# A change to a kernel

A Trainium2 kernel in raw Bass. Each change is traced through the code before it is run; then its result is given, and at the end why.

## The inputs

From the reference program:

~~~python
D_MODEL = 1024
BATCH = 1
SEQ = 128
DEPTH = 1
DEC_BATCH = 1
DEC_SEQ = 1024
PAST_LEN = 128
GRID_W = 64
H_A = 8
DK_A = 128
DV_A = 128
D_QK = H_A * DK_A
D_VA = H_A * DV_A
CHUNK = 64
CONV_K = 4
CONV_PAD_L = 2
D_B = 1024
NB_B = 8
BW_B = D_B // NB_B
LRU_C = 8.0
EPS = 1e-6
OFF_QKV = 2 * D_QK + D_VA
OFF_ZA = OFF_QKV + D_VA
OFF_XB = OFF_ZA + D_B
OFF_ZB = OFF_XB + D_B
IN_COLS = OFF_ZB + 4 * H_A
kernel_name = 'hybrid_gdn_rglru_prefix_diffusion_step'
~~~

The reference program's inputs, by name, type and shape:

~~~text
x_prompt: float32 [1, 128, 1024]
x_sample: float32 [1, 1024, 1024]
state_a_fwd: float32 [1, 1, 8, 128, 128]
state_a_bwd: float32 [1, 1, 8, 128, 128]
state_b_fwd: float32 [1, 1, 1024]
state_b_bwd: float32 [1, 1, 1024]
c: float32 [1, 1024]
c_ctx: float32 [1024]
norm_w: float32 [1, 1024]
w_mod: float32 [1, 1024, 3072]
b_mod: float32 [1, 3072]
w_in: float32 [1, 1024, 6176]
conv_a_w: float32 [1, 4, 3072]
conv_a_b: float32 [1, 3072]
a_log_fwd: float32 [1, 8]
dt_bias_fwd: float32 [1, 8]
a_log_bwd: float32 [1, 8]
dt_bias_bwd: float32 [1, 8]
onorm_a_w: float32 [1, 128]
conv_b_w: float32 [1, 4, 1024]
conv_b_b: float32 [1, 1024]
lru_wa_fwd: float32 [1, 8, 128, 128]
lru_ba_fwd: float32 [1, 1024]
lru_wx_fwd: float32 [1, 8, 128, 128]
lru_bx_fwd: float32 [1, 1024]
lru_lambda_fwd: float32 [1, 1024]
lru_wa_bwd: float32 [1, 8, 128, 128]
lru_ba_bwd: float32 [1, 1024]
lru_wx_bwd: float32 [1, 8, 128, 128]
lru_bx_bwd: float32 [1, 1024]
lru_lambda_bwd: float32 [1, 1024]
w_proj_a: float32 [1, 1024, 1024]
w_proj_b: float32 [1, 1024, 1024]
w_gate: float32 [1, 1024, 2048]
b_gate: float32 [1, 2048]
w_out: float32 [1, 1024, 1024]
final_norm_w: float32 [1024]
~~~

## The kernel

This version passes the check below. Parts that the changes do not touch are left out, as marked.

~~~python
from contextlib import ExitStack
import concourse.bass as bass
import numpy as np
from concourse import mybir
F32 = mybir.dt.float32
F32R = mybir.dt.float32r
ALU = mybir.AluOpType
ACT = mybir.ActivationFunctionType
AX = mybir.AxisListType
P = 128
D = 1024
KT = D // P
# ... lines 13 to 17 left out
NG = NT // TG
GW = TG * P
DIRS = 2
# ... lines 21 to 24 left out
TAPS, PAD_L = 4, 2
GAP = TAPS - 1
# ... lines 27 to 70 left out
def split_product(pe, out, hi, lo, rhi, rlo, k, last, stop=True):
    pe.matmul(out, hi, rhi, start=(k == 0), stop=False)
    pe.matmul(out, hi, rlo, start=False, stop=False)
    return pe.matmul(out, lo, rhi, start=False, stop=(last and stop))
# ... lines 75 to 84 left out
def front_stage(nc, R, A, oa, rows, decay_rows, gate_rows):
    with ExitStack() as ctx:
# ... lines 87 to 139 left out
        dtb, alog, ea = (sb(n, [P, DIRS, H]) for n in ("dt_bias", "a_log", "exp_a_log"))
        lu, lw, ll, lr = (sb(n, [P, DIRS * H]) for n in ("lam_u", "lam_w", "lam_l", "lam_r"))
        state = sb("d_state", [P, DIRS, P])
        state0 = sb("d_state0", [P, DIRS, P])
        vnu = sb("d_vnu", [P, DIRS, P])
        vk = sb("d_vk", [P, DIRS, P])
        vn = sb("d_vn", [P, DIRS, P])
        ssk = sb("d_ssk", [P, NT])
        ssk4 = sb("d_ssk4", [P, NT])
        rinv = sb("d_rinv", [P, NT])
        root = sb("d_root", [P, NT])
        ncol = sb("d_nc", [P, DIRS, NT])
        nrest = sb("d_nc_rest", [P, DIRS, NT])
        ssq = sb("d_ssq", [P, 2, NT])
        sso = sb("d_sso", [P, NT])
        osum = sb("d_osum", [P, NT])
        ro = sb("d_ro", [P, NT])
        half = sb("d_half", [P, 2, NT])
        bank = [ctx.enter_context(nc.psum_tensor(f"db{i}", [P, 512], F32)) for i in range(8)]
        kacc = kq[:, 0:NT, :]
        cc = kq[:, NT:NI, :].rearrange("p t c -> p (t c)")
        batch = qg[:, :, :, :].rearrange("p d t c -> p (d t c)")
        amat, xmat, tmp = batch[:, 0:BB], batch[:, BB:2 * BB], batch[:, 2 * BB:2 * BB + 2 * P]
        row = (rows[:, 0, :], rows[:, 1, :], row2[:, :])
        row_of = lambda h, c: row[2 if h == H - 1 and c == 3 else (h + (2, 0, 1, 2)[c]) % 3]
        spans = lambda g: ((PAD_L, 0, CTX), (PAD_L + LAT0, CTX, GW)) if g == 0 else ((PAD_L + GAP + g * GW, 0, GW),)
        NF = NG + 1
        vinv = lambda d, t: (w1, w2)[d][:, d * NT + t, :]
        einv = lambda d, t: (w2, w1)[d][:, d * NT + t, :]
        rc = (slice(0, 3 * B), slice(B, P))
        S = {n: sem("d_" + n) for n in (
            "w_in", "w_hi", "w_lo",  "proj_mm", "proj_out", "clear", "taps", "tap0", "silu_t", "silu", "sq_q", "ssq_mm", "ssq",
            "kt", "ssk", "kn", "ssk4", "nc", "root", "kk", "u", "bf", "bb", "bin", "uz", "x_set", "sol", "t1", "t2",
            "w1d", "w1p", "w2c", "w2p", "w_lod", "tz", "vt_mm", "vt", "kq_mm", "kqt", "mt", "mt_out", "it", "it_out", "eg_in",
            "qg", "gr_in", "dsel", "dexp", "st_in", "p1", "vnu", "p2", "vk", "vn", "p3", "st", "st0", "st_store", "ov",
            "consts_in", "rows_in", "small_in", "rows_zero", "c_in", "c_t", "c_done", "sil_c_t", "silu_c", "ident_in", "wm0", "wm1",
            "wm2", "wm3", "x0", "x1", "x2", "rows_t", "par_done", "mod_k", "mod_row", "mod_t", "mod", "x_sq", "x_ms", "x_rstd", "x_n", "x_t",
            "x_e", "wg_hi", "wg_lo", "h_f", "h_hi", "h_lo", "g_mm", "g_row", "g_t", "g_copy", "act_exp", "dve_w", "act_ln",
            "act_th", "gates_raw", "beta", "cum_mm", "cum_exp", "dec_t", "dec_copy", "dec_out", "gl_in0", "gl_in1", "gl_in2", "gl_mm",
            "gl_copy", "gl_bias", "gl_row", "gl_out", "o0", "osq", "osum", "ro", "kacc", "z_t", "z2", "ot", "fin", "oa_store", "own")}
        ctx.callback(nc.all_engine_barrier)
        ctx.callback(lambda: nc.clear_and_free_semaphores(sems))
        block = ctx.enter_context(nc.Block())
        w_in = A["w_in"][0].rearrange("(k p) n -> p k n", p=P)
        conv_a = A["conv_a_w"][0].rearrange("a (r p) -> (a r) p", p=P)
        row1 = lambda name: A[name][0].rearrange("(r p) -> r p", p=P)
        bcast = lambda name: A[name].broadcast_to([P, H])
        sources = [
            (0, 0, conv_a, 96), (0, 96, row1("conv_a_b"), 24), (0, 120, row1("norm_w"), KT),
            (1, 0, A["conv_b_w"][0].rearrange("a (r p) -> (a r) p", p=P), 32), (1, 32, row1("conv_b_b"), 8),
            (1, 40, row1("lru_ba_fwd"), 8), (1, 48, row1("lru_bx_fwd"), 8),
            (1, 56, row1("lru_ba_bwd"), 8), (1, 64, row1("lru_bx_bwd"), 8),
            (1, 72, row1("lru_lambda_fwd"), 8), (1, 80, row1("lru_lambda_bwd"), 8),
            (1, 88, row1("b_gate"), 16), (1, 104, row1("onorm_a_w"), 1),
            (2, 0, A["c_ctx"].rearrange("(r p) -> r p", p=P), 8), (2, 8, row1("c"), 8),
            (2, 16, A["state_b_fwd"][0, 0].rearrange("(r p) -> r p", p=P), 8),
            (2, 24, A["state_b_bwd"][0, 0].rearrange("(r p) -> r p", p=P), 8),
            (2, 32, row1("b_mod")[0:2 * KT, :], 2 * KT),
        ]
        small = [(dtb[:, 0, :], bcast("dt_bias_fwd")), (dtb[:, 1, :], bcast("dt_bias_bwd")),
                 (alog[:, 0, :], bcast("a_log_fwd")), (alog[:, 1, :], bcast("a_log_bwd")),
                 (wg, A["w_in"][0, :, 6 * D:6 * D + 4 * H].rearrange("(k p) n -> p k n", p=P))]
        consts = [(tri, A["consts"][:, 0:M_ID * P]), (ones_, A["consts"][:, M_ONE * P:NM * P])]
        NW, NX = 4, 3
        B_SHIFT, B_SCALE = PC + 32, PC + 40
        order = lambda h, s: 3 * h + ((0, 2, 1)[s] if h == 0 else s)
        QKV = (1, 2, 0)
        PRE, PERW = 3, 4
        NBLK = PRE + PERW * (H - 1) + 3
        STEPS = NT
        block_of = lambda h, c: PRE + PERW * h + (c if h < H - 1 or c < 2 else 2)
        column_of = [D, 0, 2 * D]
        for h_ in range(H):
            column_of += ([c * D + (h_ + 1) * P for c in QKV] if h_ < H - 1 else [4 * D, 5 * D]) + [3 * D + h_ * P]
        def low_done(eng, j):
            h, c = divmod(j - PRE, PERW)
            if j < PRE or c < 2 or j == 0:
                eng.wait_ge(S["w_lo"], j + 1 if j < PRE else PRE + 2 * h + c + 1)
            else:
                eng.wait_ge(S["w_lod"], 2 * h + c - 1)
# ... lines 220 to 228 stand in the diff
                if j:
                    low_done(sp, j - 1)
                sp.dma_start(wst[:, :, :], w_in[:, :, column_of[j]:column_of[j] + P]).then_inc(S["w_in"], 16)
            def decay_in(h):
                for d in range(DIRS):
                    src = decay_rows[GR_NEGCUM * DIRS + d, h * NT:(h + 1) * NT, :].rearrange("t p -> (t p)").unsqueeze(0)
                    sp.dma_start(dt[:, d * NT:(d + 1) * NT, :].rearrange("p t c -> p (t c)"),
                                 src.broadcast_to([P, NT * P])).then_inc(S["gr_in"], 16)
            def state_in(h):
                if h:
                    sp.wait_ge(S["ov"], h * STEPS * DIRS)
                for d, name in enumerate(("state_a_fwd", "state_a_bwd")):
                    sp.dma_start(state[:, d, :], A[name][0, 0, h]).then_inc(S["st_in"], 16)
            def store_branch(h):
                sp.wait_ge(S["fin"], (h + 1) * NF)
                sp.dma_start(oa[h * P:(h + 1) * P, :], cc).then_inc(S["oa_store"], 16)
            def x_load(t):
                src = A["x_prompt"][0] if t == 0 else A["x_sample"][0, (t - 1) * P:t * P, :]
                if t >= NX:
                    sp.wait_ge(S["x_n"], t - NX + 1)
                sp.dma_start(x[t % NX], src).then_inc(S[f"x{t % NX}"], 16)
            def mod_load(n):
                if n >= NW:
                    sp.wait_ge(S["mod_k"], n - NW + 1)
                sp.dma_start(wmod[n % NW], A["w_mod"][0, n // 2 * P:(n // 2 + 1) * P, n % 2 * D:(n % 2 + 1) * D]
                             ).then_inc(S[f"wm{n % NW}"], 16)
            for a, src in enumerate((A["c_ctx"], A["c"][0])):
                sp.dma_start(crow[a * KT:(a + 1) * KT, :], src.rearrange("(k p) -> k p", p=P)).then_inc(S["c_in"], 16)
            x_load(0)
            x_load(1)
            sp.wait_ge(S["rows_zero"], 1)
            for t in range(NT):
                if t < KT:
                    mod_load(2 * t)
                    mod_load(2 * t + 1)
                if t + 2 < NT:
                    x_load(t + 2)
                if t in (1, 2):
                    for c, r, src, n in sources[(t - 1) * 9:t * 9]:
                        sp.dma_start(rows_in_[r:r + n, c, :], src).then_inc(S["rows_in"], 16)
                elif t == 3:
                    for dst, src in small:
                        sp.dma_start(dst, src).then_inc(S["small_in"], 16)
                elif t == 4:
                    load(0)
                elif t == 5:
                    for dst, src in consts:
                        sp.dma_start(dst, src).then_inc(S["consts_in"], 16)
                elif t == 7:
                    load(1)
            load(2)
            load(3)
            sp.wait_ge(S["dec_copy"], 1)
            sp.dma_start(decay_rows.rearrange("a r p -> r a p"), dec_rows).then_inc(S["dec_out"], 16)
            sp.wait_ge(S["dec_out"], 16)
            decay_in(0)
            def gate_rows_in(ks):
                for k in ks:
                    if k == 0:
                        sp.wait_ge(S["taps"], 3 * H)
                    elif k == 1:
                        sp.wait_ge(S["vt_mm"], H * NG)
                    elif k == 2:
                        sp.wait_ge(S["z2"], H - 1)
                    else:
                        sp.wait_ge(S["gl_mm"], k - NL + 1)
                    sp.dma_start(wlast[k % NL], A["w_mod"][0, k * P:(k + 1) * P, 2 * D:3 * D]
                                 ).then_inc(S[f"gl_in{k % NL}"], 16)
            for h in range(H):
                last = h == H - 1
                state_in(h)
                load(block_of(h, 1))
                if not last:
                    load(block_of(h, 2))
                if last:
                    gate_rows_in((0, 1))
                    load(block_of(h, 3))
                    gate_rows_in((2,))
                    store_branch(h - 1)
                    gate_rows_in(range(3, KT))
# ... lines 309 to 315 left out
                if not last:
                    sp.wait_ge(S["kqt"], (h + 1) * NG * DIRS)
# ... lines 318 to 325 left out
                if not last:
# ... lines 327 to 338 left out
        def _(pool):
# ... lines 340 to 386 left out
            for h in range(H):
                last = h == H - 1
# ... lines 389 to 416 left out
                if not last:
# ... lines 418 to 424 left out
        def _(act):
# ... lines 426 to 467 left out
            def first_tap(h, s):
# ... lines 469 to 473 left out
                elif s == 1:
                    act.wait_ge(S["vt_mm"], h * NG)
                elif s == 2:
# ... lines 477 to 479 left out
            def silu_tanh(h, s):
                act.wait_ge(S["taps"], order(h, s) + 1)
                if order(h, s):
                    act.wait_ge(S["silu"], order(h, s))
# ... lines 484 to 487 left out
            def square_q(h):
                act.wait_ge(S["silu"], order(h, 2) + 1)
# ... lines 490 to 579 left out
            for h in range(H):
                last = h == H - 1
# ... lines 582 to 618 left out
                if not last:
# ... lines 620 to 623 left out
                if not last:
# ... lines 625 to 634 left out
                def rows_out(d):
                    for g in range(NG):
                        n = d * NG + g
                        act.wait_ge(S["mt"], h * 2 * NG + n + 1)
                        act.activation(umat[:, d * NT + TG * g:d * NT + TG * (g + 1), rc[d]],
                                       mt_bank(n)[:, 0:TG * 3 * B].rearrange("p (t c) -> p t c", c=3 * B), ACT.Copy
                                       ).then_inc(S["mt_out"], 1)
# ... lines 642 to 646 left out
                def back_out(level, d):
                    width = level * B
                    dst = (w1, w2)[d]
                    prow = (3 - level) * B if d == 0 else (level - 1) * B
                    irow = prow if d == 0 else level * B
                    col = (4 - level) * B if d == 0 else 0
                    parts = ((0, NT),) if level == 1 else ((0, 5), (5, NT))
                    for p, (t0, t1) in enumerate(parts):
                        act.wait_ge(S["it"], h * 10 + (0, 2, 6)[level - 1] + d * len(parts) + p + 1)
                        act.activation(dst[irow:irow + B, d * NT + t0:d * NT + t1, col:col + width],
                                       back_bank(level, d, p)[prow:prow + B, 0:(t1 - t0) * width].rearrange(
# ... lines 658 to 660 left out
                if not last:
# ... lines 662 to 667 left out
                if not last:
                    high(block_of(h + 1, 0))
                for s in range(STEPS):
# ... lines 671 to 688 left out
                    if not last:
# ... lines 690 to 693 left out
                        elif s == 1:
                            silu_tanh(h + 1, 1)
                        elif s == 5:
                            silu_tanh(h + 1, 2)
                        elif s == 7:
# ... lines 699 to 701 left out
                    elif s == STEPS - 1:
# ... lines 703 to 707 left out
        def _(pe):
# ... lines 709 to 797 left out
                    mm = pe.matmul(bank[2 + n][:, d * HT:(d + 1) * HT], pair[d],
                                   gam[:, d].rearrange("p h t -> p (h t)"), start=True, stop=True)
                mm.then_inc(S["cum_mm"], 1)
            project(2, 0)
            pe.wait_ge(S["cum_exp"], 2)
            for a, kind in enumerate((G_NEGCUM, G_EXPCUM)):
                for d in range(DIRS):
                    mm = pe.transpose(bank[1][0:HT, (2 * a + d) * P:(2 * a + d + 1) * P],
                                      R.gates[:, kind, d].rearrange("p h t -> p (h t)"), ident)
            mm.then_inc(S["dec_t"], 1)
            project(2, 1)
            project(2, 2)
            pe.wait_ge(S["cum_exp"], 4)
            for h in range(H):
                last = h == H - 1
                key = lambda t: k2[:, h % 2, tile_at(t):tile_at(t) + P]
                query = lambda t: q2[:, tile_at(t):tile_at(t) + P]
                value = lambda t: v2[:, tile_at(t):tile_at(t) + P]
                pe.wait_ge(S["sq_q"], h + 1)
                for t in range(NT):
                    mm = pe.matmul(bank[5][:, t:t + 1], cb_[:, tile_at(t):tile_at(t) + P], ones, start=True, stop=True)
                mm.then_inc(S["ssq_mm"], 1)
                for g in range(NG):
                    turned(bank[2 + g], key, g).then_inc(S["kt"], 1)
                def gram(g, at):
                    for t in range(TG * g, TG * (g + 1)):
                        mm = pe.matmul(at[:, t % TG * P:(t % TG + 1) * P], key(t), key(t), start=True, stop=True)
                    mm.then_inc(S["kk"], 1)
                pe.wait_ge(S["ssq"], h + 1)
                gram(0, bank[5])
                project(block_of(h, 0), 0)
                pe.wait_ge(S["kn"], h * NG + 1)
                gram(1, bank[2])
                pe.wait_ge(S["kn"], h * NG + 2)
                gram(2, bank[3])
                pe.wait_ge(S["kn"], h * NG + 3)
                if h == 0:
                    pe.wait_ge(S["silu"], 3)
                turned(bank[4], value, 0).then_inc(S["vt_mm"], 1)
                project(block_of(h, 0), 1)
                pe.wait_ge(S["u"], h * 2 * NG + 2)
                turned(bank[5], value, 1).then_inc(S["vt_mm"], 1)
                pe.wait_ge(S["u"], h * 2 * NG + 4)
                turned(bank[2], value, 2).then_inc(S["vt_mm"], 1)
                project(block_of(h, 0), 2)
                if h:
                    pe.wait_ge(S["u"], h * 2 * NG + 6)
                    for g, b in enumerate((3, 0, 1)):
                        branch_turned(h - 1, g, bank[b])
                for g, b in enumerate((4, 5, 2)):
                    pe.wait_ge(S["vt"], h * NG + g + 1)
                    for t in range(TG * g, TG * (g + 1)):
                        mm = pe.matmul(bank[b][:, t % TG * P:(t % TG + 1) * P], key(t), query(t), start=True, stop=True)
                    mm.then_inc(S["kq_mm"], 1)
                for g in range(NG):
                    project(block_of(h, 1), g)
                if not last:
                    for g in range(NG):
                        project(block_of(h, 2), g)
                else:
                    pe.wait_ge(S["proj_out"], block_of(h, 3) * NG)
                    for k in range(KT):
                        pe.wait_ge(S[f"gl_in{k % NL}"], 16 * (k // NL + 1))
                        for n in range(2):
                            mm = pe.matmul(bank[6 + n][0:2, :], sc[:, :, k], wlast[k % NL][:, n * 512:(n + 1) * 512],
                                           start=(k == 0), stop=(k == KT - 1))
                        mm.then_inc(S["gl_mm"], 1)
                if not last:
                    project(block_of(h, 3), 0, range(0, 4))
                pe.wait_ge(S["uz"], (h + 1) * Q)
                if h:
                    pe.wait_ge(S["fin"], h * NF)
                for n in range(2 * NG):
                    d, g = divmod(n, NG)
                    if n == 0:
                        pe.wait_ge(S["w2c"], h * 4 + 2)
                        pe.wait_ge(S["w2p"], h * 4 + 2)
                    elif n == NG:
                        if last:
                            pe.wait_ge(S["gl_row"], 2)
# ... lines 878 to 884 stand in the diff
                    mm.then_inc(S["mt"], 1)
                def back(level, d):
                    width = level * B
                    col = (4 - level) * B if d == 0 else 0
                    parts = ((0, NT),) if level == 1 else ((0, 5), (5, NT))
                    for p, (t0, t1) in enumerate(parts):
                        for t in range(t0, t1):
                            mm = pe.matmul(back_bank(level, d, p)[0:3 * B, (t - t0) * width:(t - t0 + 1) * width],
                                           umat[:, d * NT + t, rc[d]], vinv(d, t)[:, col:col + width],
                                           start=True, stop=True)
# ... lines 895 to 900 stand in the diff
                pe.wait_ge(S["w2p"], h * 4 + 4)
                back(1, 1)
                project(block_of(h, 3), 1, range(0, 2))
                pe.wait_ge(S["it_out"], h * 10 + 1)
                back(2, 0)
                pe.wait_ge(S["it_out"], h * 10 + 2)
                back(2, 1)
                project(block_of(h, 3), 1, range(2, 3))
                pe.wait_ge(S["it_out"], h * 10 + 4)
                back(3, 0)
# ... lines 911 to 917 stand in the diff
                        project(block_of(h, 3), g, (k,))
                def outputs(s):
                    for d in range(DIRS):
                        t = step_tile(s, d)
                        pe.wait_ge(S["vn"], (h * STEPS + s) * DIRS + d + 1)
                        at = bank[0][:, 0:P] if t == 0 else bank[(t - 1) // 4][:, (t - 1) % 4 * P:((t - 1) % 4 + 1) * P]
                        pe.matmul(at, kq[:, d * NT + t, :], vn[:, d, :], start=(s == 0 and d == 0),
                                  stop=(s == 0 and d == 1) or s == STEPS - 1,
                                  skip_group_check=True).then_inc(S["ov"], 1)
                pe.wait_ge(S["it_out"], h * 10 + 10)
                for s in range(STEPS):
                    if s:
                        if s == 1:
                            pe.wait_ge(S["st_in"], (h + 1) * 16 * DIRS)
                            pe.wait_ge(S["st0"], (h + 1) * DIRS)
                        for d in range(DIRS):
                            t = step_tile(s, d)
                            if s > 1:
                                pe.wait_ge(S["st"], (h * (STEPS - 2) + s - 2) * DIRS + d + 1)
                            pe.matmul(bank[2 + 2 * d][:, 0:P], key(t), state[:, d, :], start=True, stop=True
                                      ).then_inc(S["p1"], 1)
                    if s:
                        fill(s)
                    for d in range(DIRS):
                        t = step_tile(s, d)
                        if s:
                            pe.wait_ge(S["vnu"], (h * (STEPS - 1) + s - 1) * DIRS + d + 1)
                            pe.wait_ge(S["vn"], (h * STEPS + s - 1) * DIRS + d + 1)
                        elif d == 0:
                            pe.wait_ge(S["vt"], (h + 1) * NG)
                        pe.matmul(bank[3 + 2 * d][:, 0:P], vinv(d, t), vnu[:, d, :] if s else vt[:, t, :],
                                  start=True, stop=True).then_inc(S["p2"], 1)
                    if s == 0:
                        fill(s)
                    else:
                        if s == 1:
                            pe.wait_ge(S["qg"], (h + 1) * DIRS)
                            pe.wait_ge(S["o0"], h + 1)
                        for d in range(DIRS):
                            t = step_tile(s, d)
                            pe.matmul(bank[(t - 1) // 4][:, (t - 1) % 4 * P:((t - 1) % 4 + 1) * P], qg[:, d, t, :],
                                      state[:, d, :], start=(s == 1), stop=False, skip_group_check=True)
                    if s < STEPS - 1:
                        for d in range(DIRS):
                            t = step_tile(s, d)
                            pe.wait_ge(S["vk"], (h * (STEPS - 1) + s) * DIRS + d + 1)
                            pe.matmul(bank[2 + 2 * d][:, P:2 * P], kn[:, t, :], vk[:, d, :], start=True, stop=True
                                      ).then_inc(S["p3"], 1)
                    outputs(s)
            for g, b in enumerate((3, 0, 1)):
                branch_turned(H - 1, g, bank[b])
        @block.vector
        def _(dve):
            n_own = [0]
            def link(ins):
                n_own[0] += 1
                ins.then_inc(S["own"], 1)
                dve.wait_ge(S["own"], n_own[0])
            def conv(h, s, taps):
                dst, c, src = (k2[:, h % 2, :], v2[:, :], q2[:, :])[s], QKV[s], row_of(h - 1, s)
                par = lambda a: R.par[:, PA_CONV + (a * 3 + c) * H + h:PA_CONV + (a * 3 + c) * H + h + 1]
                j = order(0, s) if h == 0 else block_of(h - 1, s)
                for a in taps:
                    if a == 1 and h:
                        dve.wait_ge(S["tap0"], 3 * (h - 1) + s + 1)
                    if a == 0:
                        dve.wait_ge(S["proj_out"], (j + 1) * NG)
                        ins = dve.tensor_scalar(dst, src[:, 0:CONV], par(0), par(4), ALU.mult, ALU.add)
                    else:
                        ins = dve.scalar_tensor_tensor(out=dst, in0=src[:, a:a + CONV], scalar=par(a),
                                                       in1=dst, op0=ALU.mult, op1=ALU.add)
                    if a < TAPS - 1:
                        link(ins)
                    else:
                        ins.then_inc(S["taps"], 1)
            def silu(h, s):
                dst = (k2[:, h % 2, :], v2[:, :], q2[:, :])[s]
                dve.wait_ge(S["silu_t"], order(h, s) + 1)
                dve.scalar_tensor_tensor(out=dst, in0=cb_[:, :], scalar=1.0, in1=dst, op0=ALU.add,
                                         op1=ALU.mult).then_inc(S["silu"], 1)
# ... lines 998 to 1105 left out
            conv(0, 0, range(TAPS))
            dve.wait_ge(S["dec_t"], 1)
            dve.tensor_copy(dec_rows.rearrange("r a p -> r (a p)"), bank[1][0:HT, :]).then_inc(S["dec_copy"], 1)
            silu(0, 0)
            conv(0, 2, range(TAPS))
# ... lines 1111 to 1114 left out
            silu(0, 2)
            conv(0, 1, range(TAPS))
            for h in range(H):
                last = h == H - 1
# ... lines 1119 to 1130 left out
                                             ).then_inc(S["nc"], 1)
                dve.wait_ge(S["nc"], (h + 1) * DIRS)
                if h == 0:
                    silu(0, 1)
                for g in range(NG):
                    dve.wait_ge(S["kk"], h * NG + g + 1)
                    for d in range(DIRS):
                        if g == 0:
                            dve.wait_ge(S["dexp"], h * NI + (d + 1) * NT)
                        for t in range(TG * g, TG * (g + 1)):
                            ins = dve.scalar_tensor_tensor(out=umat[:, d * NT + t, :],
                                                           in0=bank[(5, 2, 3)[g]][:, t % TG * P:(t % TG + 1) * P],
                                                           scalar=ncol[:, d, t:t + 1], in1=dt[:, d * NT + t, :],
                                                           op0=ALU.mult, op1=ALU.mult)
                        ins.then_inc(S["u"], 1)
                    if h and g == 1:
                        norms(h - 1)
                for d in range(DIRS):
                    ins = dve.tensor_tensor(nrest[:, d, :], ncol[:, d, :], R.gates[:, G_EXPREST, d, h, :], ALU.mult)
                link(ins)
                dve.wait_ge(S["u"], (h + 1) * 2 * NG)
                if h:
                    dve.wait_ge(S["w1p"], h * 2)
                    dve.wait_ge(S["w1d"], h * 2)
                for b in range(Q):
                    bs = slice(b * B, (b + 1) * B)
                    dve.transpose(out=temp[bs, :].rearrange("p (b n) -> p n b", n=B)[:, 0:NT, :],
                                  in_=umat[bs, 0:NT, bs]).then_inc(S["bf"], 1)
                dve.wait_ge(S["bf"], (h + 1) * Q)
                dve.wait_ge(S["bb"], (h + 1) * Q)
                dve.wait_ge(S["tz"], h + 1)
                if h:
                    dve.wait_ge(S["ov"], h * STEPS * DIRS)
                dve.transpose(out=amat, in_=temp[:, :]).then_inc(S["bin"], 1)
                dve.wait_ge(S["bin"], h + 1)
                dve.wait_ge(S["x_set"], 2 * h + 2)
                def solve(k):
                    n, m = B - 1 - k, k + 1
                    prod = tmp[:, 0:n * m].rearrange("p (i c) -> p i c", c=m)
                    low_rows = xmat[:, (k + 1) * B:BB].rearrange("p (i c) -> p i c", c=B)[:, :, 0:m]
                    link(dve.tensor_tensor(prod, amat[:, k * B + k + 1:(k + 1) * B].unsqueeze(2).broadcast_to([P, n, m]),
                                           xmat[:, k * B:k * B + m].unsqueeze(1).broadcast_to([P, n, m]), ALU.mult))
                    link(dve.tensor_tensor(low_rows, low_rows, prod, ALU.add))
                for k in range(B - 1):
                    solve(k)
                    if h and k == 10:
                        z_gate(h - 1)
                    elif not last and k == 12:
                        low(block_of(h, 2))
                    elif h and k in (13, 14, 15):
                        branch_out(h - 1, k - 13)
                    elif k == 26:
                        low(block_of(h, 3))
                dve.transpose(out=amat.rearrange("p (c n) -> p c n", n=B),
                              in_=xmat.rearrange("p (i c) -> p c i", c=B)).then_inc(S["t2"], 1)
                dve.transpose(out=temp[:, :], in_=xmat).then_inc(S["t1"], 1)
                dve.wait_ge(S["t1"], h + 1)
                if last:
                    dve.wait_ge(S["gl_mm"], KT)
                    dve.wait_ge(S["gl_bias"], 16)
                    for n in range(2):
                        ns = slice(n * 512, (n + 1) * 512)
                        dve.tensor_tensor(wlast[0][0:2, ns], bank[6 + n][0:2, :], wlast[1][0:2, ns], ALU.add
                                          ).then_inc(S["gl_row"], 1)
                for b in range(2):
                    bs = slice(b * B, (b + 1) * B)
                    dve.tensor_copy(w1[bs, :, bs], temp[bs, :].rearrange("p (b n) -> p n b", n=B)[:, 0:NI, :]
                                    ).then_inc(S["w1d"], 1)
                if h:
                    dve.wait_ge(S["oa_store"], h * 16)
                for g in range(NG):
                    dve.wait_ge(S["kq_mm"], h * NG + g + 1)
                    for d in range(DIRS):
                        ts = slice(d * NT + TG * g, d * NT + TG * (g + 1))
                        dve.tensor_tensor(kq[:, ts, :], v3(bank[(4, 5, 2)[g]][:, 0:GW]), dt[:, ts, :], ALU.mult
                                          ).then_inc(S["kqt"], 1)
                def scaled_queries(d):
                    dve.wait_ge(S["eg_in"], (h + 1) * DIRS * 16)
                    dve.tensor_tensor(qg[:, d, 1:NT, :].rearrange("p t c -> p (t c)"),
                                      qg[:, d, 1:NT, :].rearrange("p t c -> p (t c)"), q2[:, LAT0:LAT0 + LAT],
# ... lines 1211 to 1220 stand in the diff
                            t = step_tile(s, d)
                            dve.wait_ge(S["p1"], (h * (STEPS - 1) + s - 1) * DIRS + d + 1)
                            dve.scalar_tensor_tensor(out=vnu[:, d, :], in0=bank[2 + 2 * d][:, 0:P],
                                                     scalar=R.column(G_EXPCUM, h, d, t), in1=vt[:, t, :], op0=ALU.mult,
                                                     op1=ALU.add).then_inc(S["vnu"], 1)
                    if s < STEPS - 1:
                        for d in range(DIRS):
                            t = step_tile(s, d)
                            dve.wait_ge(S["p2"], (h * STEPS + s) * DIRS + d + 1)
                            if s:
                                dve.wait_ge(S["p3"], (h * (STEPS - 1) + s - 1) * DIRS + d + 1)
                            dve.tensor_scalar(vk[:, d, :], bank[3 + 2 * d][:, 0:P], nrest[:, d, t:t + 1], None, ALU.mult
                                              ).then_inc(S["vk"], 1)
                        if s:
                            for d in range(DIRS):
                                t = step_tile(s, d)
                                dve.wait_ge(S["p3"], (h * (STEPS - 1) + s) * DIRS + d + 1)
                                dve.scalar_tensor_tensor(out=state[:, d, :], in0=state[:, d, :],
                                                         scalar=R.column(G_EXPALL, h, d, t),
# ... lines 1240 to 1251 stand in the diff
            z_gate(H - 1)
            for g in range(NG):
                branch_out(H - 1, g)
def tail_stage(nc, R, A, oa, ob, gb, gate_rows, rows):
    with ExitStack() as ctx:
        sb = lambda name, shape, dt=F32: ctx.enter_context(nc.sbuf_tensor(name, shape, dt))
        sems = []
        def sem(name):
            sems.append(nc.alloc_semaphore(name))
            return sems[-1]
        mixed = sb("mixed", [P, KT, TOK])
        wst = sb("s_w", [P, 2, KT, P])
        whi = sb("s_w_hi", [P, 2, KT, P], F32R)
        wlo = sb("s_w_lo", [P, 2, KT, P], F32R)
        with nc.sbuf_tensor("l_tg", [P, 4, CONV], F32) as tg:
            pass
        m_in = sb("m_in", [P, 2, TOK])
        hi5, lo5 = sb("o_w_hi5", [P, D], F32R), sb("o_w_lo5", [P, D], F32R)
        sb("l_pad", [P, 4 * CONV - 2 * TOK - 2 * D])
        with ExitStack() as early:
            eb = lambda name, shape: early.enter_context(nc.sbuf_tensor(name, shape, F32))
            a = eb("l_a", [P, DIRS, CONV])
            th = eb("l_th", [P, DIRS, CONV])
            z2 = eb("l_z2", [P, TOK])
            zt = eb("l_zt", [P, TOK])
            xc = eb("l_xc", [P, CONV])
            gst = eb("l_gates", [P, 2, TOK])
            gw = eb("l_gate_w", [P, 4, P])
        NMORE = KT - 3
        whi_more = sb("o_w_hi", [P, NMORE, D], F32R)
        wlo_more = sb("o_w_lo", [P, NMORE, D], F32R)
        sb("o_pad", [P, 2 * DIRS * CONV + 2 * TOK + CONV + 2 * TOK + 4 * P - 2 * NMORE * D])
        nb = R.gates[:, :, :, :, :].rearrange("p a d h t -> p (a d h t)")[0:DIRS * H, 0:P]
        ss = sb("o_ss", [P, 2])
        ms = sb("o_ms", [P, 2])
        rs = sb("o_rs", [P, 2])
        mhalf = sb("o_mhalf", [P, 1])
        bank = [ctx.enter_context(nc.psum_tensor(f"mb{i}", [P, 512], F32)) for i in range(8)]
        raw, zraw = rows[:, 0, :], rows[:, 1, 0:TOK]
        NO = 3
        ost = (rows[:, 0, 0:TOK], rows[:, 1, 0:TOK], m_in[:, 1, :])
        sg = m_in[:, 0, :]
        x = wst[:, :, :, :].rearrange("p a k n -> p a (k n)")
        y, sq, fw = mixed[:, 0:2, 0:D], mixed[:, 2, 0:D], mixed[:, 3, 0:D]
        gate = rows[:, :, 0:D]
        HALF = D // 2
        GN = CONV // NG
        NGATE = 4 * NG
        S = {n: sem("t_" + n) for n in (
            "w_in0", "w_in1", "w_hi", "w_lo", "mm", "gw_in", "gate_mm", "gate_t", "taps", "own", "z_t", "z2", "a", "th", "a2",
            "m", "root", "p", "b", "scan", "states", "out", "store", "nb_t", "nb", "nb_out", "xz_out", "gate", "gb_out0", "gb_out1", "gb_in",
             "o_in0", "o_in1", "o_in2", "o_hi", "o_lo", "tile", "fold", "mix", "mix_hi", "mix_lo",
            "gate_in", "half", "x_in0", "x_in1", "o_mm", "scaled", "y", "ss", "ms", "rs", "fin", "store0", "store1", "g_half")}
        ctx.callback(nc.all_engine_barrier)
        ctx.callback(lambda: nc.clear_and_free_semaphores(sems))
        block = ctx.enter_context(nc.Block())
        w_in = A["w_in"][0].rearrange("(k p) n -> p k n", p=P)
        w_gate = A["w_gate"][0].rearrange("(k p) n -> p k n", p=P)
        w_br = [A[n][0].rearrange("(k p) n -> p k n", p=P) for n in ("w_proj_a", "w_proj_b")]
        gate_w = [A[n][0] for n in ("lru_wa_fwd", "lru_wx_fwd", "lru_wa_bwd", "lru_wx_bwd")]
        blocks, turn_of, n_gate = [], [], 0
        for i in range(H):
            kinds = "xgzg" if i < H - 2 else "xgz" if i == H - 2 else "ggg"
            turn_of.append(len(blocks))
            for kind in kinds:
                if kind == "g":
                    blocks.append(("g", n_gate))
                    n_gate += 1
                else:
                    blocks.append((kind, i + 1))
        turn_of.append(len(blocks))
        FIRST_A = len(blocks)
        FIRST_B = FIRST_A + KT
        blocks += [("a", k) for k in range(KT)] + [("b", k) for k in range(KT)]
        NB = len(blocks)
        stream = list(range(FIRST_B))
        for k in range(KT):
            stream += [FIRST_B + k] + ([NB + k] if k < KT - 2 else [])
        stream += [NB + KT - 2, NB + KT - 1]
        place = {item: j for j, item in enumerate(stream)}
# ... lines 1332 to 1363 left out
        def _(sp):
# ... lines 1365 to 1373 left out
            def branch_in(n):
# ... lines 1375 to 1377 left out
                elif n == 1:
                    sp.wait_ge(S["z2"], H)
                elif n == 2:
# ... lines 1381 to 1397 left out
            for p in range(FIRST_A):
# ... lines 1399 to 1405 left out
                elif p == turn_of[i]:
                    for n in range(2):
                        branch_in(n)
                elif p == FIRST_A - 2:
                    branch_in(2)
                elif p == FIRST_A - 1:
# ... lines 1412 to 1478 left out
        def _(act):
            def high(item):
# ... lines 1481 to 1484 left out
                elif item == NB:
# ... lines 1486 to 1488 left out
                elif item >= NB + KT - 2:
                    act.wait_ge(S["mm"], (item - KT + 1) * NG)
                act.activation(whi_of(item), wst[:, j % 2], ACT.Copy).then_inc(S["w_hi"], 1)
            def evac(p, g):
# ... lines 1493 to 1498 left out
                elif kind == "z":
# ... lines 1500 to 1502 left out
                elif kind == "g":
# ... lines 1504 to 1589 left out
        def _(pe):
# ... lines 1591 to 1597 left out
            def project(p):
# ... lines 1599 to 1601 left out
                for g, ks in groups:
# ... lines 1603 to 1611 left out
                    elif p in (FIRST_A - 1, FIRST_B - 1, NB - 1) and g == NG - 1:
# ... lines 1613 to 1653 left out
        def _(dve):
# ... lines 1655 to 1659 left out
            def convolve(i):
# ... lines 1661 to 1663 left out
                for k in range(1, TAPS):
                    ins = dve.scalar_tensor_tensor(out=xc[:, :], in0=raw[:, k:k + CONV], scalar=par(k, i),
                                                   in1=xc[:, :], op0=ALU.mult, op1=ALU.add)
                    if k < TAPS - 1:
# ... lines 1668 to 1810 left out
~~~

## The check

Each version is built for the chip and then run in the instruction-level simulator with its race detector on. The run must end, and the outputs must be finite and agree with the reference within bounds. A version can fail by a data race, a semaphore race, a deadlock, NaN or inf, wrong values, a read of memory that it has not written, or a refusal by the build. The simulator fills memory that was never written with NaN and refuses most reads of bytes that still belong to an earlier tile.

## Change 1, to the kernel above

~~~diff
--- before.py
+++ after.py
@@ -220,9 +220,9 @@
         def step_tile(s, d):
             return s if (s == 0 or d == 0) else NT - s
         def back_bank(level, d, p):
-            return bank[d if level == 1 else (2 + 2 * d + p if level == 2 else 2 * d + p)]
+            return bank[4 + d if level == 1 else (2 + 2 * d + p if level == 2 else 2 * d + p)]
         def mt_bank(n):
-            return bank[(0, 1, 3, 2, 4, 5)[n]]
+            return bank[(0, 1, 3)[n % NG]]
         @block.sync
         def _(sp):
             def load(j):
@@ -878,7 +878,8 @@
                         project(block_of(h, 3), 0, range(0 if last else 4, 6))
                         pe.wait_ge(S["w1p"], (h + 1) * 2)
                         pe.wait_ge(S["w1d"], (h + 1) * 2)
-                        pe.wait_ge(S["kqt"], (h + 1) * NG * DIRS)
+                    if n >= NG:
+                        pe.wait_ge(S["mt_out"], h * 2 * NG + n - NG + 1)
                     for t in range(TG * g, TG * (g + 1)):
                         mm = pe.matmul(mt_bank(n)[:, t % TG * 3 * B:(t % TG + 1) * 3 * B], umat[:, d * NT + t, :],
                                        einv(d, t)[:, rc[d]], start=True, stop=True)
@@ -895,6 +896,7 @@
                         mm.then_inc(S["it"], 1)
                 project(block_of(h, 3), 0, range(6, KT))
                 pe.wait_ge(S["mt_out"], h * 2 * NG + NG)
+                pe.wait_ge(S["kqt"], (h + 1) * NG * DIRS)
                 back(1, 0)
                 pe.wait_ge(S["mt_out"], h * 2 * NG + 2 * NG)
                 pe.wait_ge(S["w2c"], h * 4 + 4)
@@ -911,7 +913,7 @@
                 pe.wait_ge(S["it_out"], h * 10 + 6)
                 back(3, 1)
                 units = [(g, k) for g in range(1, NG) for k in range(KT)][3:]
-                per_step = (1, 2, 0, 2, 2, 2, 2, 2, 0) if not last else (1, 2, 1, 2, 1, 2, 1, 2, 1)
+                per_step = (1, 2, 2, 2, 2, 1, 2, 1, 0) if not last else (1, 2, 1, 2, 1, 2, 1, 2, 1)
                 def fill(s):
                     first = sum(per_step[:s])
                     for g, k in units[first:first + per_step[s]]:
@@ -1211,10 +1213,10 @@
                                       ALU.mult).then_inc(S["qg"], 1)
                 if not last:
                     conv(h + 1, 0, range(1, TAPS))
+                    conv(h + 1, 1, range(1, TAPS))
+                    silu(h + 1, 0)
                 for d in range(DIRS):
                     scaled_queries(d)
-                if not last:
-                    conv(h + 1, 1, range(1, TAPS))
                 for s in range(STEPS):
                     if s:
                         for d in range(DIRS):
@@ -1240,12 +1242,10 @@
                                                          in1=bank[2 + 2 * d][:, P:2 * P], op0=ALU.mult, op1=ALU.add
                                                          ).then_inc(S["st"], 1)
                     if not last:
-                        if s == 0:
-                            silu(h + 1, 0)
-                        elif s == 2:
+                        if s == 2:
                             silu(h + 1, 1)
-                        elif s in (3, 4, 5):
-                            conv(h + 1, 2, (s - 2,))
+                        elif s in (1, 3, 4):
+                            conv(h + 1, 2, ((1, 3, 4).index(s) + 1,))
                         elif s == 6:
                             silu(h + 1, 2)
             norms(H - 1)
~~~

### Trace

1. Hunks, in order.
 - `back_bank`: level 1 moves from banks 0, 1 to banks 4, 5. `mt_bank`: from (0,1,3,2,4,5) by n to (0,1,3)[n % NG].
 - PE `mt` loop: the `kqt` wait at n == NG goes; for n >= NG a wait on `mt_out` >= h*6+n-2 comes in.
 - PE: the `kqt` wait, with the same value, now stands before `back(1, 0)`.
 - PE `per_step` for non-last heads: (1,2,0,2,2,2,2,2,0) becomes (1,2,2,2,2,1,2,1,0).
 - DVE: `conv(h+1,1,1..3)` and `silu(h+1,0)` now precede `scaled_queries`.
 - DVE step loop: `silu(h+1,0)` leaves s=0; taps 1, 2, 3 of `conv(h+1,2)` move from s=3,4,5 to s=1,3,4.

2. Constants. `row` slices end at `GW = TG * P`, and `parts` run (0,5),(5,NT); `units` runs g=1,2, so NG=3, and STEPS=NT=9, giving TG=3. `mt_out` and `mt` rise by 6 per head, `it_out` by 10, `kqt` by 6. These agree with `h * 2 * NG` and `h * 10` in the code.

3. Reuse of the `mt` banks. Trips: n=0 bank 0, n=1 bank 1, n=2 bank 3, n=3 bank 0, n=4 bank 1, n=5 bank 3. Can n=3 overwrite bank 0 before ScalarE has copied n=0 out? The wait at n=3 is h*6+1. `rows_out` raises `mt_out` once per n, in order, on the activation that reads `mt_bank(n)`. So h*6+1 means n=0 is out. At n=4 the value is h*6+2, at n=5 h*6+3, the n=2 copy. Each closes its own bank, and PE and ScalarE never share a bank at that time. ScalarE picks the bank by the same function, so reader and writer agree.

4. Can the new wait stall for ever? Values h*6+1..3 need only `rows_out(0)`, which waits on `mt` h*6+1..3, raised by trips 0 to 2 that PE has already issued. Formerly `back(1,0)` needed h*6+3 as well, only later. A cycle would need ScalarE to wait, directly or through another engine, on PE work behind the new wait, such as trips 3 to 5, ahead of `rows_out(0)`; the printed `rows_out` asks for `mt` in rising order. The calls themselves are left out, but nothing printed makes such a cycle.

5. What did the old `kqt` wait protect? `kq_mm` products sit in banks (4,5,2) for g=0,1,2, and VectorE reads them before raising `kqt`. The old trips 3, 4, 5 wrote banks 2, 4, 5. The new trips write only 0, 1, 3, so no trip touches those banks. The first PE write to any of 4, 5, 2 after `kq_mm` is now `back(1,0)` in bank 4, directly behind `pe.wait_ge(S["kqt"], (h + 1) * NG * DIRS)`. `back(1,1)` in 5 and `back(2,0)` in 2 follow on the same queue. Banks 0, 1, 3 at trips 0 to 2 were already the passing version's choice, and the earlier users there, `branch_turned(h-1)`, are closed by `fin` >= h*NF.

6. Level banks after that. `back(2,0)` writes banks 2, 3. Bank 3 held trips 2 and 5; `mt_out` >= h*6+6 stands before `back(1,1)`, so both are copied. `back(2,1)` writes 4, 5, which hold level 1: it waits `it_out` >= h*10+2, both level-1 copies. `back(3,0)` writes 0, 1, holding only `mt` trips, all out. `back(3,1)` writes 2, 3, level 2 of d=0, covered by `it_out` h*10+6. The steps wait h*10+10 first. The Trainium skill's PSUM page makes any two engines in the same bank and quadrant a collision; every pairing here has a semaphore between.

7. Operands `umat` and w2/w1. `rows_out(0)` writes `umat[:, 0:9, rc[0]]` while trips 3 to 5 read `umat[:, 9:18]`. Disjoint. The `w1p` and `w1d` waits at n == NG remain, and `einv(1,t)` is w1.

8. `per_step`. New sum: 1+2+2+2+2+1+2+1+0 = 13; `units` has 16-3 = 13, so each product is issued once. The group g=1 (five units left) ends at s=2 instead of s=3; g=2 starts at s=3 instead of s=4. Its bank is handed out in `project`, whose lines are left out, as is the ScalarE copy of the z block. Could g=2 at s=3 wait on a copy that ScalarE makes only after `vn` of step 3? In the last head, cumulative counts 1,3,4,6 also begin g=2 at s=3, which shows the pace to be workable there; for other heads the deciding lines are not printed.

9. `conv(h+1,1)` earlier. Taps 1..3 wait `tap0` >= 3h+2, from `first_tap(h+1,1)`, which waits `vt_mm` >= (h+1)*3, already issued by PE before `kq_mm`. v2 is therefore read out before it is rewritten. `link` orders the in-place taps. The `taps` order stays s=0, 1, 2, so the counts by `order` hold: for h=0, order(1,0)=3 waits 4, given by conv(1,0).

10. `silu(h+1,0)` before `scaled_queries`. It waits `silu_t` >= order(h+1,0)+1. `silu_tanh(h+1,0)` waits `taps` order+1, raised by the preceding `conv(h+1,0)`, and `silu` >= 3(h+1), raised by the previous head's silus. Data: dst is `k2[:, (h+1)%2]`, the other half from the `key` that PE reads in head h. Does ScalarE reach `silu_tanh(h+1,0)` without first waiting on `qg` or on `vk` of step 0? That instruction's place is left out: before the loop, or in the s=0 branch. If ScalarE there waited first on `p3` of step 0, `vk` would now come behind the silu and a cycle would form. `vn` of step 0 needs `p2`, which PE issues without any of the moved work; whether it waits for more is left out. The printed branch `elif s == 1: silu_tanh(h + 1, 1)` shows head h+1's first tanh is earlier than s=1's end.

11. `conv(h+1,2)`: `(1, 3, 4).index(s) + 1` gives taps 1, 2, 3 at s=1, 3, 4. Tap 1 waits `tap0` >= 3h+3 at the end of s=1. q2 is last read by `scaled_queries`, which is earlier on VectorE, and by `kq_mm`. `first_tap(h+1,2)` is not in the printed s=1 or s=5 branches; a place at s=0 meets the new request. `silu(h+1,1)` at s=2 still follows tanh at s=1; `silu_tanh(h+1,2)` at s=5 now finds its taps done sooner. In-place accumulation across step gaps is kept by `link`.

12. Forecast: every printed bank and buffer handover closes. The riskiest new access is PE trip n=3 into bank 0, closed by `pe.wait_ge(S["mt_out"], h * 2 * NG + n - NG + 1)`. The residual danger is a deadlock through the unprinted ScalarE order around `silu_tanh(h+1,0)`, `first_tap(h+1,2)` and the z copies. The printed lines point to a pass.

Verdict before the run: it passes the check (chance of passing: 66 in 100).

### Result

The version passed the check. It also gave the right result on a Trainium2 chip.

## Why change 1 passed

A near version failed with a data race:

~~~text
PsumBankConflict: PSUM bank conflict (core 0): Activation READ(db0) and the earlier PE WRITE(db0) both use PSUM bank 0, partitions 0-31, and nothing orders them: the earlier instruction is PE instruction #735 and engine Activation is only synchronized with PE instructions through #722.
Prior Instruction I-3804 :  PE Matmult wait:S[d_mt_out]>=3 out=[dt.float32@db0_set:[[512, 96], [1, 32]]] in=[dt.float32@d_w1_set+96:[[2304, 128], [1, 32]], dt.float32@d_u_set:[[2304, 128], [1, 96]]] start_tensor_calc=True stop_tensor_calc=True tile_size=(128, 128) tile_position=(0, 0) 
[cut]
~~~

From that version to this one:

~~~diff
--- before.py
+++ after.py
@@ -221,5 +221,5 @@
             return s if (s == 0 or d == 0) else NT - s
         def back_bank(level, d, p):
-            return bank[d if level == 1 else (2 + 2 * d + p if level == 2 else 2 * d + p)]
+            return bank[4 + d if level == 1 else (2 + 2 * d + p if level == 2 else 2 * d + p)]
         def mt_bank(n):
             return bank[(0, 1, 3)[n % NG]]
@@ -897,4 +897,5 @@
                 project(block_of(h, 3), 0, range(6, KT))
                 pe.wait_ge(S["mt_out"], h * 2 * NG + NG)
+                pe.wait_ge(S["kqt"], (h + 1) * NG * DIRS)
                 back(1, 0)
                 pe.wait_ge(S["mt_out"], h * 2 * NG + 2 * NG)
@@ -903,5 +904,4 @@
                 back(1, 1)
                 project(block_of(h, 3), 1, range(0, 2))
-                pe.wait_ge(S["kqt"], (h + 1) * NG * DIRS)
                 pe.wait_ge(S["it_out"], h * 10 + 1)
                 back(2, 0)
~~~

The bank rotation `bank[(0, 1, 3)[n % NG]]` puts trip n=3, the first of d=1, back into bank 0. `back(1, 0)` waits only for `mt_out` at h*6+3, so trip 3 need not yet be copied out. It is safe because `4 + d if level == 1` sends level 1 to bank 4. Bank 4 held a `kq_mm` product, and `pe.wait_ge(S["kqt"], (h + 1) * NG * DIRS)`, now ahead of `back(1, 0)`, waits until VectorE has read it. Trip 3 itself is guarded by the new `mt_out` wait.

The near version keeps level 1 in bank `d` and places the `kqt` wait after `back(1, 1)`. Its message names a matmul waiting for `d_mt_out` at 3, with 32 columns from `d_w1_set+96`: that is `back(1, 0)` of head 0 in bank 0. The ScalarE read is likely the `rows_out(1)` copy of trip 3. It is ordered through PE #722, and 6 matmuls of trips 4 and 5, 6 of the projection (3 for each of 2 k) and one more make #735, which fits.

The deciding rule is in the message: both use bank 0, partitions 0-31, unordered. The PSUM skill page states the same hazard by bank and quadrant. The base kernel avoided it with trips 3 to 5 in banks 2, 4, 5.

The trace in hindsight. Steps 5 and 6 decide it: level 1 in banks 4 and 5 behind `kqt`, and banks 0, 1, 3 drained before reuse. The trace did not say why level 1 had to leave bank 0; its final choice of trip 3's own write as riskiest is not the near version's fault, which is `back(1, 0)` overtaking trip 3's copy.

Step 2, "`row` slices end at `GW = TG * P`": the ends in GW belong to `spans`. Step 9, "Taps 1..3 wait `tap0`": only a == 1 waits, by `if a == 1 and h`; the others follow by `link`.

Steps 4, 5, 8, 10 and 11 leaned on left-out lines: the ScalarE order, the banks of `project` and the source of `vn`. The pass settles the deadlock doubts of 8, 10 and 11 for this version.

To carry over. When PSUM banks are rotated so that later products reuse earlier banks, check every later writer of those banks against the copy of the last product placed there, since a wait sized for the old layout may cover only the first round.
